# A change to a kernel

A Trainium2 kernel in raw Bass. Each change is traced through the code before it is run; then its result is given, and at the end why.

## The inputs

From the reference program:

~~~python
D_MODEL = 1024
BATCH = 1
SEQ = 2048
DEPTH = 1
N_MIXERS = 2
N_POOL_LAYERS = (DEPTH + N_MIXERS - 1) // N_MIXERS
N_LRU_LAYERS = DEPTH // N_MIXERS
N_META = 16
POOL_WINDOWS = (2, 4, 8, 16)
N_POOL_GROUPS = len(POOL_WINDOWS)
POOL_GROUP = D_MODEL // N_POOL_GROUPS
LRU_WIDTH = D_MODEL
LRU_HEADS = 4
LRU_HEAD_DIM = LRU_WIDTH // LRU_HEADS
LRU_C = 8.0
CONV_WIDTH = 4
CONV_LEFT = 1
N_DIRS = 2
N_EXPERTS = 16
CAPACITY_FACTOR = 2
D_EXPERT = 2048
RMS_EPS = 1e-6
kernel_name = "hybrid_pool_rglru_ec_moe_encoder"
_drawn_inputs = setup_inputs
def setup_inputs(seed: int = 0) -> dict:
    key = jax.random.key(seed)
    ks = jax.random.split(key, 20)
    f32 = jnp.float32
    nrm = lambda k, s: jax.random.normal(k, s, f32)
    R, H, hd = LRU_WIDTH, LRU_HEADS, LRU_HEAD_DIM
    a8 = jax.random.uniform(ks[12], (N_LRU_LAYERS, N_DIRS, R), f32, 0.9, 0.999)
    s = a8 ** (1.0 / LRU_C)
    lam = jnp.log(s) - jnp.log1p(-s)
    return {
        "x": nrm(ks[0], (BATCH, SEQ, D_MODEL)),
        "meta_tokens": nrm(ks[1], (N_META, D_MODEL)),
        "norm_mix": 1.0 + 0.02 * nrm(ks[2], (DEPTH, D_MODEL)),
        "norm_ffn": 1.0 + 0.02 * nrm(ks[3], (DEPTH, D_MODEL)),
        "norm_final": 1.0 + 0.02 * nrm(ks[4], (D_MODEL,)),
        "pool_w": nrm(ks[5], (N_POOL_LAYERS, N_POOL_GROUPS, POOL_GROUP, POOL_GROUP)) * POOL_GROUP ** -0.5,
        "pool_scale": 1.0 + 0.02 * nrm(ks[6], (N_POOL_LAYERS, D_MODEL)),
        "lru_w_in": nrm(ks[7], (N_LRU_LAYERS, D_MODEL, 2 * R)) * D_MODEL ** -0.5,
        "lru_conv_w": nrm(ks[8], (N_LRU_LAYERS, CONV_WIDTH, R)) * CONV_WIDTH ** -0.5,
        "lru_conv_b": 0.01 * nrm(ks[9], (N_LRU_LAYERS, R)),
        "lru_w_gates": nrm(ks[10], (N_LRU_LAYERS, N_DIRS, 2, H, hd, hd)) * hd ** -0.5,
        "lru_b_gates": 0.01 * nrm(ks[11], (N_LRU_LAYERS, N_DIRS, 2, H, hd)),
        "lru_lambda": lam,
        "lru_w_out": nrm(ks[13], (N_LRU_LAYERS, R, D_MODEL)) * R ** -0.5,
        "router_w": nrm(ks[14], (DEPTH, D_MODEL, N_EXPERTS)) * D_MODEL ** -0.5,
        "moe_w_gate": nrm(ks[15], (DEPTH, N_EXPERTS, D_MODEL, D_EXPERT)) * D_MODEL ** -0.5,
        "moe_w_up": nrm(ks[16], (DEPTH, N_EXPERTS, D_MODEL, D_EXPERT)) * D_MODEL ** -0.5,
        "moe_w_down": nrm(ks[17], (DEPTH, N_EXPERTS, D_EXPERT, D_MODEL)) * D_EXPERT ** -0.5,
    }
def setup_inputs(seed=0):
    import zlib
    import numpy as np
    out = dict(_drawn_inputs(seed))
    spreads = {}
    factors = {'meta_tokens': 6.924,
     'norm_mix': 3.501,
     'norm_ffn': 4.969,
     'norm_final': 2.862,
     'pool_scale': 3.45}
    for name, (base, spread) in spreads.items():
        noise = np.random.default_rng([zlib.crc32(name.encode()), seed]).standard_normal(out[name].shape)
        drawn = base * np.exp(spread * noise) if base else spread * noise
        out[name] = __import__('jax').numpy.asarray(drawn.astype(out[name].dtype))
    for name, factor in factors.items():
        out[name] = (out[name] * factor).astype(out[name].dtype)
    return out
~~~

## The kernel

This version passes the check below. Parts that the changes do not touch are left out, as marked.

~~~python
from contextlib import ExitStack
import numpy as np
import concourse.bass as bass
from concourse import mybir
D = 1024
SEQ = 2048
META = 16
T = SEQ + META
NE = 16
CAP = 2 * T // NE
F = 2048
WINDOWS = (2, 4, 8, 16)
G = len(WINDOWS)
GD = D // G
EPS = 1e-6
P = 128
KD = D // P
KF = F // P
HALO = 8
STEP = P - 2 * HALO
NT = -(-(T - 2 * HALO) // STEP)
LAST = T - P
NC24 = 24
NEG_SLOT = -1000.0
SLOT0 = CAP // 2
NBITS = 30
TOK_BLOCKS = ((0, 128), (128, 128), (256, CAP - 256))
def tile_start(c):
    return min(STEP * c, LAST)
def tile_valid(c):
    lo = 0 if c == 0 else (HALO if c < NT - 1 else tile_start(NT - 2) + P - HALO - LAST)
    hi = P if c == NT - 1 else P - HALO
    return lo, hi
def constant_columns():
    cols = {}
    at = 0
    for name, n in (("pool", 3 * G * P), ("ident", P), ("tri", P), ("same_expert", P), ("first", NE),
                    ("slots", CAP), ("reset", NE * NT), ("valid", NT), ("valid_m1", NT),
                    ("tok_hi", NT), ("tok_lo", NT), ("bits", NBITS + 1)):
        cols[name] = (at, at + n)
        at += n
    return cols, at
def constants():
    cols, n = constant_columns()
    a = np.zeros((P, n), np.float32)
    def put(name, v):
        a[:, cols[name][0]:cols[name][1]] = np.asarray(v, np.float32).reshape(P, -1)
    pool = np.zeros((P, 3, G, P), np.float64)
# ... lines 49 to 56 left out
    put("pool", pool)
    put("ident", np.eye(P))
    k = np.arange(P)
    put("tri", k[:, None] < k[None, :])
    put("same_expert", (k[:, None] % NE) == (k[None, :] % NE))
    put("first", k[:, None] == np.arange(NE)[None, :])
    put("slots", np.broadcast_to(np.arange(CAP) - SLOT0, (P, CAP)))
    reset = np.ones((P, NE, NT))
    reset[:, :, 0] = 0
    put("reset", reset)
    valid = np.zeros((P, NT))
# ... lines 68 to 73 left out
    put("valid_m1", valid - 1)
    put("tok_hi", tok // 16)
    put("tok_lo", tok % 16)
    put("bits", np.broadcast_to(np.array([2.0 ** (NBITS - 1 - b) for b in range(NBITS)] + [0.0]),
                                (P, NBITS + 1)))
    return a
def encoder_kernel(nc: bass.Bass, x, meta_tokens, norm_mix, norm_ffn, norm_final, pool_w, pool_scale,
                   router_w, moe_w_gate, moe_w_up, moe_w_down, consts, out):
    f32, f32r = mybir.dt.float32, mybir.dt.float32r
    bf16, i32 = mybir.dt.bfloat16, mybir.dt.int32
    ALU = mybir.AluOpType
    ACT = mybir.ActivationFunctionType
    AX = mybir.AxisListType
    ds = bass.ds
    cols, NCONST = constant_columns()
    POOL_COLS = cols["pool"][1]
    h_acc = nc.dram_tensor("h_acc", [T, D], f32, kind="Internal").ap()
    u_rows = nc.dram_tensor("u_rows", [T, D], f32, kind="Internal").ap()
# ... lines 92 to 96 left out
    with ctx:
        def sb(name, shape, dt, where=ctx):
            return where.enter_context(nc.sbuf_tensor(name, shape, dt))
        def sem(name):
            return ctx.enter_context(nc.semaphore(name))
        raw = sb("raw", [P, 4, 8 * 256], f32)
        w_hi = sb("w_hi", [P, 4, 8, P], f32r)
        w_lo = sb("w_lo", [P, 4, 8, P], f32r)
# ... lines 105 to 107 left out
        slot = sb("slot", [P, NE + 1, 20], f32)
        vals = sb("vals", [P, NE + 1, 20, 5], bf16)
        listed = sb("listed", [P, 3, 5], f32)
        eps = sb("eps", [P, 1], f32)
        carrier = sb("carrier", [P, 2], f32)
        phase12 = ExitStack()
        cst = sb("cst", [P, NCONST], f32, phase12)
# ... lines 115 to 136 left out
        phase2 = ExitStack()
        lg = sb("lg", [P, NT, NE], f32, phase2)
        peak = sb("peak", [P, NT], f32, phase2)
        total = sb("total", [P, NT], f32, phase2)
        aff = sb("aff", [P, NC24, NE], f32, phase2)
        aff_t = sb("aff_t", [P, 3 * P], f32, phase2)
        above = sb("above", [P, 3 * P], f32, phase2)
        count = sb("count", [P, 1], f32, phase2)
        bits_i = sb("bits_i", [P, NBITS + 1], i32, phase2)
        miss = sb("miss", [P, 1], i32, phase2)
        cand = sb("cand", [P, 1], i32, phase2)
        thr_diag = sb("thr_diag", [P, NE], f32, phase2)
        thr = sb("thr", [P, NE], f32, phase2)
        picked = sb("picked", [P, 2, NT, NE], bf16, phase2)
        tile_tot = sb("tile_tot", [P, 2, NE, NT], f32, phase2)
        tile_cum = sb("tile_cum", [P, 2, NE, NT], f32, phase2)
        need = sb("need", [P, NE], f32, phase2)
        rank = sb("rank", [P, 2, NE, NT], f32, phase2)
        chosen = sb("chosen", [P, NE, NT], f32, phase2)
        place = sb("place", [P, NE, NT], f32, phase2)
        rest = sb("rest", [P, NE, NT], f32, phase2)
        phase2.close()
        phase12.close()
        idx = sb("idx", [P, 3], i32)
# ... lines 161 to 165 left out
        picks = sb("picks", [P, 20, CAP], bf16)
# ... lines 167 to 175 left out
        bank = ctx.enter_context(nc.psum_tensor("bank", [P, 8, 512], f32))
        def const(name):
            a, b = cols[name]
            return cst[:, a:b]
        def quarter_view(s, half):
            return raw[:, s, :].rearrange("p (k f) -> p k f", k=8)[:, :, half * P:(half + 1) * P]
        def two_banks(b):
            return bank[:, b:b + 2, :].rearrange("p a b -> p (a b)")
        loaded_pool = sem("loaded_pool")
        loaded_pw = sem("loaded_pw")
        loaded_c = sem("loaded_c")
# ... lines 187 to 194 left out
        setup_p = sem("setup_p")
# ... lines 196 to 211 left out
        route_v = sem("route_v")
        shifted = sem("shifted")
        exped = sem("exped")
        aff_turned = sem("aff_turned")
        aff_t_done = sem("aff_t_done")
        counted = sem("counted")
        summed = sem("summed")
        thr_ready = sem("thr_ready")
        thr_spread = sem("thr_spread")
        picked_done = sem("picked_done")
        prefixed = sem("prefixed")
        split_hi = sem("split_hi")
        split_lo = sem("split_lo")
        picks_done = sem("picks_done")
# ... lines 226 to 246 left out
        fin_loaded = [sem(f"fin_loaded{s}") for s in range(4)]
        fin_stored = [sem(f"fin_stored{s}") for s in range(4)]
        block = ctx.enter_context(nc.Block())
        SMALL = 5
        QE = 48
        NFIN = SEQ // P
        FIRST, TURNS, BODY = 3, 3, 4
        def upto(i0, j, a):
            return i0 + a + 1 + BODY * j
        def turn(i0, j, a, ring):
            return (i0 + a) // ring + 1 + (BODY // ring) * j
        @block.sync
        def _(sp):
            def load_tile(t, s, rows=None):
                src = x2[ds(STEP * t - META, P), :] if rows is None else rows
                sp.dma_start(h_in[:, s, :], src).then_inc(loaded_h[s], 16)
            sp.dma_start(h_in[0:META, 0, :], meta_tokens).then_inc(loaded_h[0], 16)
            sp.dma_start(h_in[META:P, 0, :], x2[0:P - META, :]).then_inc(loaded_h[0], 16)
            sp.dma_start(cst[:, 0:POOL_COLS], consts[:, 0:POOL_COLS]).then_inc(loaded_pool, 16)
            sp.dma_start(pw[:], pool_w[0].rearrange("g (k p) d -> p (g k) d", p=P)).then_inc(loaded_pw, 16)
            sp.dma_start(pscale[:], pool_scale[0].partition_broadcast(P)).then_inc(loaded_pw, 16)
# ... lines 268 to 270 left out
            load_tile(2, 2)
            sp.dma_start(nffn[:], norm_ffn[0].partition_broadcast(P)).then_inc(loaded_c, 16)
            sp.dma_start(rw[:], router_w[0].rearrange("(k p) e -> p k e", p=P)).then_inc(loaded_c, 16)
            sp.dma_start(ident[:], consts[:, cols["ident"][0]:cols["ident"][1]]).then_inc(loaded_c, 16)
            load_tile(3, 3)
            sp.dma_start(cst[:, POOL_COLS:], consts[:, POOL_COLS:]).then_inc(loaded_c, 16)
            sp.dma_start(nfin[:], norm_final.partition_broadcast(P)).then_inc(loaded_c, 16)
            def tile_out(i0, j, load=None):
                if isinstance(j, int):
                    lo, hi = tile_valid(i0)
                    row0 = tile_start(i0)
                else:
                    lo, hi = HALO, P - HALO
                    row0 = STEP * i0 + (BODY * STEP) * j
                s = i0 % 2
                sp.wait_ge(mixed, upto(i0, j, 0))
                sp.dma_start(h_acc[ds(row0 + lo, hi - lo), :], h_mid[lo:hi, s, :]).then_inc(stored_h[s], 16)
                if load is not None:
                    load(i0 + 4 + BODY * j, i0 % 4)
                sp.wait_ge(normed, upto(i0, j, 0))
                sp.dma_start(u_rows[ds(row0 + lo, hi - lo), :], u_out[lo:hi, s, :]).then_inc(stored_u[s], 16)
            def load_last_tile(t, s):
                load_tile(t, s, x2[LAST - META:SEQ, :])
# ... lines 294 to 298 left out
            def load_piece(view, e, c, s, down=False):
                src = view[e, :, :, c * 256:(c + 1) * 256] if not down else view
                sp.dma_start(raw[:, s, :].rearrange("p (k f) -> p k f", k=8), src).then_inc(loaded_w[s], 16)
            for n, view in enumerate((gate_v, up_v, gate_v, up_v)):
                load_piece(view, 0, n // 2, n)
            for i in range(FIRST - 1 + BODY * TURNS, NT):
                tile_out(i, 0, load_last_tile if i + 4 == NT - 1 else None)
            def gate_up_pieces(e, col, at):
                for n, view in enumerate((gate_v, up_v, gate_v, up_v)):
                    sp.wait_ge(split_lo, at + 2 * n)
                    src = view[ds(e, 1), :, :, ds(col + 256 * (n // 2), 256)]
                    sp.dma_start(raw[:, n, :].rearrange("p (k f) -> p k f", k=8),
                                 src.rearrange("o p k f -> (o p) k f"))\
                      .then_inc(loaded_w[n], 16)
            def expert_pieces(n):
                with sp.Fori(1, 4) as b:
                    gate_up_pieces(n, 512 * b, QE * n + 8 * b - 6)
                for m in range(8):
                    sp.wait_ge(split_lo, QE * n + 32 + 2 * m - 6)
                    src = down_v[ds(n, 1), :, (m % 2) * 8:(m % 2) * 8 + 8, (m // 2) * 256:(m // 2) * 256 + 256]
                    sp.dma_start(raw[:, m % 4, :].rearrange("p (k f) -> p k f", k=8),
                                 src.rearrange("o p k f -> (o p) k f"))\
                      .then_inc(loaded_w[m % 4], 16)
# ... lines 322 to 325 left out
            for n, view in enumerate((gate_v, up_v)):
                sp.wait_ge(split_lo, QE * NE - 6 + 2 * n)
                load_piece(view, 0, 0, n)
            sp.wait_ge(scattered, 48 * NE)
            sp.wait_ge(split_lo, QE * NE + 3)
            def load_final(r, s):
                sp.dma_start(raw[:, s, 0:D], h_acc[ds(512 * r + META + P * s, P), :]).then_inc(fin_loaded[s], 16)
            def store_final(r, s):
                sp.wait_ge(fin_scaled, 4 * r + s + 1)
                sp.dma_start(out[0, ds(512 * r + P * s, P), :], raw[:, s, D:2 * D]).then_inc(fin_stored[s], 16)
            for s in range(4):
                load_final(0, s)
# ... lines 338 to 346 left out
        def _(pool):
            nc.gpsimd.memset(carrier[:], 0.0).then_inc(carrier_set, 1)
            pool.wait_ge(carrier_set, 1)
            nc.gpsimd.memset(ones[:], 1.0).then_inc(setup_p, 1)
            nc.gpsimd.memset(ones_b[:], 1.0).then_inc(setup_p, 1)
            nc.gpsimd.memset(slot[:], NEG_SLOT).then_inc(setup_p, 1)
            nc.gpsimd.memset(vals[:], 0.0).then_inc(setup_p, 1)
            nc.gpsimd.memset(listed[:], 0.0).then_inc(setup_p, 1)
            pool.wait_ge(loaded_c, 16 * SMALL)
            nc.gpsimd.tensor_copy(tri_b[:], const("tri")).then_inc(setup_p, 1)
            nc.gpsimd.tensor_copy(iota[:], const("slots")).then_inc(setup_p, 1)
            def carry_wait():
                nc.gpsimd.tensor_tensor(carrier[:, 0:1], carrier[:, 1:2], carrier[:, 1:2], ALU.mult)\
                  .then_inc(carrier_set, 1)
            def gather():
                for b, (_, n) in enumerate(TOK_BLOCKS):
                    pool.indirect_dma_start(x_rows[0:n, b, :], None, u_rows,
                                            bass.IndirectOffsetOnAxis(ap=idx[0:n, b:b + 1], axis=0))\
                        .then_inc(gathered, 16)
            for s in range(2):
                tiles = len(range(s, NT, 2))
                pool.wait_ge(stored_u[s], 16 * tiles)
                pool.wait_ge(stored_h[s], 16 * tiles)
            pool.wait_ge(list_v, 5)
            gather()
            with pool.Fori(0, NE) as n:
                pool.wait_ge(list_v, 5 * n + 10)
                pool.wait_ge(carrier_set, 2 * n + 1)
                pool.wait_ge(x_turned, 8 * n + 8)
                carry_wait()
                gather()
                pool.wait_ge(y_rows_done, 6 * n + 6)
                pool.wait_ge(list_kept, 2 * n + 2)
                pool.wait_ge(carrier_set, 2 * n + 2)
                pool.wait_ge(scattered, 48 * n)
                carry_wait()
                for b, (_, k) in enumerate(TOK_BLOCKS):
# ... lines 384 to 387 left out
        def _(act):
            def root(dst, src, done):
                nc.scalar.activation(dst, src, ACT.Sqrt, bias=eps[:, 0:1], scale=1.0 / D).then_inc(done, 1)
            nc.scalar.preload_act_table(ACT.Sqrt)
            act.wait_ge(setup_v, 1)
            def square_in(i0, j, a):
                s = (i0 + a) % 4
                act.wait_ge(loaded_h[s], 16 * turn(i0, j, a, 4) + (16 if s == 0 else 0))
                if upto(i0, 0, a - 4) > 0:
                    act.wait_ge(rooted1, upto(i0, j, a - 4))
                nc.scalar.activation(squares[:], h_in[:, s, :], ACT.Square,
                                     accum_out=ss1[:, s:s + 1]).then_inc(squared1, 1)
                act.wait_ge(squared1, upto(i0, j, a))
                root(rms1[:, s:s + 1], ss1[:, s:s + 1], rooted1)
            def step(i0, j):
                def here(a):
                    return i0 + a in range(NT) or not isinstance(j, int)
# ... lines 405 to 441 left out
            def split_ahead(n, block, q):
                a = q + 3
                piece = a // 2
                act.wait_ge(loaded_w[piece % 4], 16 * (piece // 4 + 1) + 16 * (6 * n + block))
                act.wait_ge(quarters, QE * n + 8 * block + a - 3)
                nc.scalar.activation(w_hi[:, a % 4], quarter_view(piece % 4, a % 2), ACT.Copy)\
                  .then_inc(split_hi, 1)
            def round_x(k, done):
                act.wait_ge(x_turned, done)
                nc.scalar.activation(x_hi[:, k], bank[:, 4 + k % 4, 0:CAP], ACT.Copy).then_inc(x_hi_done, 1)
# ... lines 452 to 498 left out
        def _(dve):
            nc.vector.memset(eps[:], EPS).then_inc(setup_v, 1)
            def make_band(i0, j, a):
                s = (i0 + a) % 4
                kind = 1 if not isinstance(j, int) else {0: 0, NT - 1: 2}.get(i0 + a, 1)
                dve.wait_ge(rooted1, upto(i0, j, a))
                nc.vector.reciprocal(inv1[:, s:s + 1], rms1[:, s:s + 1]).then_inc(inverted1, 1)
                dve.wait_ge(inverted1, upto(i0, j, a))
                if upto(i0, 0, a - 2) > 0:
                    dve.wait_ge(pooled, upto(i0, j, a - 2))
                nc.vector.tensor_scalar(band[:, s % 2, :], const("pool")[:, kind * G * P:(kind + 1) * G * P],
                                        inv1[:, s:s + 1], None, ALU.mult).then_inc(banded, 1)
            def step(i0, j):
                def here(a):
                    return i0 + a in range(NT) or not isinstance(j, int)
# ... lines 514 to 542 left out
            for k in range(KD):
                g = k // 2
                nc.vector.scalar_tensor_tensor(out=pw[:, k, :], in0=pw[:, k, :], scalar=nmix[:, k:k + 1],
                                               in1=pscale[:, g * GD:(g + 1) * GD], op0=ALU.mult,
                                               op1=ALU.mult).then_inc(weights_scaled, 1)
            for k in range(0, KD, 4):
                dve.wait_ge(weights_hi, k // 4 + 1)
                nc.vector.tensor_tensor(pw_lo[:, k:k + 4], pw[:, k:k + 4], pw_hi[:, k:k + 4].bitcast(f32),
                                        ALU.subtract).then_inc(pw_split, 1)
            for i in range(-1, FIRST):
                if i == 1:
                    dve.wait_ge(loaded_c, 16 * SMALL)
                step(i, 0)
            with dve.Fori(0, TURNS) as j:
# ... lines 557 to 560 left out
            chain = [0]
            def link(ins):
                chain[0] += 1
                ins.then_inc(route_v, 1)
                dve.wait_ge(route_v, chain[0])
            def over_experts(ap):
                return ap.unsqueeze(2).broadcast_to([P, NT, NE])
            def by_expert(ap):
                return ap.rearrange("p c e -> p e c")
            dve.wait_ge(setup_p, 7)
            dve.wait_ge(routed, NT)
            logits = bank[:, 6, 0:NT * NE].rearrange("p (c e) -> p c e", e=NE)
            link(nc.vector.memset(aff[:], -1.0))
            link(nc.vector.tensor_reduce(peak[:], logits, AX.X, ALU.max))
            nc.vector.tensor_tensor(lg[:], logits, over_experts(peak[:]), ALU.subtract).then_inc(shifted, 1)
            link(nc.vector.tensor_copy(bits_i[:], const("bits")))
            link(nc.vector.tensor_copy(cand[:], bits_i[:, 0:1]))
            dve.wait_ge(exped, 1)
            link(nc.vector.tensor_reduce(total[:], lg[:], AX.X, ALU.add))
            link(nc.vector.reciprocal(total[:], total[:]))
            link(nc.vector.tensor_tensor(lg[:], lg[:], over_experts(total[:]), ALU.mult))
            link(nc.vector.tensor_tensor(lg[:], lg[:], over_experts(const("valid")), ALU.mult))
            nc.vector.tensor_tensor(aff[:, 0:NT, :], lg[:], over_experts(const("valid_m1")), ALU.add)\
              .then_inc(aff_turned, 1)
            dve.wait_ge(aff_t_done, 1)
            link(nc.vector.tensor_copy(aff_t[:], bank[:, 7, 0:3 * P]))
            with dve.Fori(0, NBITS) as b:
                dve.wait_ge(route_v, b + chain[0])
                nc.vector.tensor_scalar(above[:], aff_t[:], cand[:, 0:1].bitcast(f32), None, ALU.is_ge,
                                        ALU.add, accum_out=count[:, 0:1]).then_inc(counted, 1)
                dve.wait_ge(summed, b + 1)
                nc.vector.tensor_scalar(miss[:], bank[:, 5, 0:1], CAP - 0.5, const("bits")[:, ds(b, 1)],
                                        ALU.is_lt, ALU.mult).then_inc(thr_ready, 1)
                dve.wait_ge(thr_ready, b + 1)
                nc.vector.scalar_tensor_tensor(out=cand[:], in0=cand[:], scalar=bits_i[:, ds(b + 1, 1)],
                                               in1=miss[:], op0=ALU.bitwise_xor,
                                               op1=ALU.bitwise_xor).then_inc(route_v, 1)
            chain[0] += NBITS
            dve.wait_ge(route_v, chain[0])
            nc.vector.tensor_scalar(thr_diag[:], const("first"), cand[:, 0:1].bitcast(f32), None, ALU.mult)\
              .then_inc(thr_ready, 1)
            dve.wait_ge(thr_spread, 1)
            link(nc.vector.tensor_copy(thr[:], bank[:, 5, 0:NE]))
            thr_b = thr[:].unsqueeze(1).broadcast_to([P, NT, NE])
            nc.vector.tensor_tensor(picked[:, 0], aff[:, 0:NT, :], thr_b, ALU.is_gt).then_inc(picked_done, 1)
            nc.vector.tensor_tensor(picked[:, 1], aff[:, 0:NT, :], thr_b, ALU.is_equal).then_inc(picked_done, 1)
            part_of = [vals[:, 0:NE, 0:NT, 2 + k].rearrange("p e c -> p c e") for k in range(3)]
            link(nc.vector.tensor_copy(part_of[0], aff[:, 0:NT, :]))
            link(nc.vector.tensor_tensor(lg[:], aff[:, 0:NT, :], part_of[0], ALU.subtract))
            link(nc.vector.tensor_copy(part_of[1], lg[:]))
            link(nc.vector.tensor_tensor(lg[:], lg[:], part_of[1], ALU.subtract))
            link(nc.vector.tensor_copy(part_of[2], lg[:]))
            for k, name in enumerate(("tok_hi", "tok_lo")):
                link(nc.vector.tensor_copy(vals[:, 0:NE, 0:NT, k],
                                           const(name).unsqueeze(1).broadcast_to([P, NE, NT])))
            dve.wait_ge(prefixed, 4)
            for k in range(2):
                pre = bank[:, k, 0:NT * NE].rearrange("p (c e) -> p e c", e=NE)
                tot = bank[:, 2 + k, 0:NT * NE].rearrange("p (c e) -> p e c", e=NE)
                link(nc.vector.tensor_copy(tile_tot[:, k], tot))
                link(nc.vector.tensor_tensor_scan(tile_cum[:, k].rearrange("p e c -> p (e c)"), const("reset"),
                                                  tile_tot[:, k].rearrange("p e c -> p (e c)"), 0.0,
                                                  ALU.mult, ALU.add))
                link(nc.vector.tensor_tensor(rank[:, k], tile_cum[:, k], tile_tot[:, k], ALU.subtract))
                link(nc.vector.tensor_tensor(rank[:, k], pre, rank[:, k], ALU.add))
            link(nc.vector.tensor_scalar(need[:], tile_cum[:, 0, :, NT - 1], -1.0, float(CAP), ALU.mult, ALU.add))
            need_b = need[:].unsqueeze(2).broadcast_to([P, NE, NT])
            link(nc.vector.tensor_tensor(chosen[:], rank[:, 1], need_b, ALU.is_lt))
            link(nc.vector.tensor_tensor(chosen[:], chosen[:], by_expert(picked[:, 1]), ALU.mult))
            link(nc.vector.tensor_tensor(chosen[:], chosen[:], by_expert(picked[:, 0]), ALU.add))
            link(nc.vector.tensor_tensor(place[:], rank[:, 1], need_b, ALU.min))
            link(nc.vector.tensor_tensor(place[:], place[:], rank[:, 0], ALU.add))
            link(nc.vector.scalar_tensor_tensor(out=place[:], in0=place[:], scalar=-NEG_SLOT - SLOT0,
                                                in1=chosen[:], op0=ALU.add, op1=ALU.mult))
            link(nc.vector.tensor_scalar(slot[:, 0:NE, 0:NT], place[:], NEG_SLOT, None, ALU.add))
            def pick(e, c0):
                for c in range(5):
                    src = slot[:, ds(e, 1), ds(c0 + c, 1)].rearrange("p a b -> p (a b)")
                    nc.vector.tensor_scalar(picks[:, ds(c0 + c, 1), :], iota[:].unsqueeze(1), src, None,
                                            ALU.is_equal).then_inc(picks_done, 1)
            def read_list(m):
                dve.wait_ge(listed_ps, m + 1)
                nc.vector.tensor_copy(listed[:, 0:2], bank[:, 6, 0:10].rearrange("p (b v) -> p b v", v=5))\
                  .then_inc(list_v, 1)
                nc.vector.tensor_copy(listed[0:2, 2], bank[0:2, 6, 10:15]).then_inc(list_v, 1)
                dve.wait_ge(list_v, 5 * m + 2)
                nc.vector.tensor_tensor(part[:], listed[:, :, 4], listed[:, :, 3], ALU.add).then_inc(list_v, 1)
                dve.wait_ge(gathered, 48 * m)
                nc.vector.scalar_tensor_tensor(out=idx[:], in0=listed[:, :, 0], scalar=16.0,
                                               in1=listed[:, :, 1], op0=ALU.mult, op1=ALU.add)\
                  .then_inc(list_v, 1)
                dve.wait_ge(list_v, 5 * m + 4)
                nc.vector.tensor_tensor(gates[:], part[:], listed[:, :, 2], ALU.add).then_inc(list_v, 1)
            def split_rest(q, a):
                dve.wait_ge(split_hi, q + 1)
                nc.vector.tensor_tensor(w_lo[:, a % 4], quarter_view(a // 2 % 4, a % 2),
                                        w_hi[:, a % 4].bitcast(f32), ALU.subtract).then_inc(split_lo, 1)
            def rest_of_x(k, count_):
                dve.wait_ge(x_hi_done, count_)
                nc.vector.tensor_tensor(x_lo[:, k], bank[:, 4 + k % 4, 0:CAP], x_hi[:, k].bitcast(f32),
                                        ALU.subtract).then_inc(x_lo_done, 1)
            for a in range(3):
                split_rest(a, a)
            for c0 in (0, 5, 10, 15):
                pick(0, c0)
            read_list(0)
            for k in range(KD):
                rest_of_x(k, k + 1)
            with dve.Fori(0, NE) as n:
                with dve.Fori(0, 4) as b:
                    for q in range(8):
                        fc = 2 * (q // 4) + q % 2
                        if q % 4 >= 2:
                            dve.wait_ge(quarters, QE * n + 8 * b + q + 1)
                            dve.wait_ge(silu_done, KF * n + 4 * b + fc + 1)
                            nc.vector.tensor_tensor(hid[:, fc % 2], silu[:, fc], bank[:, q % 4, 0:CAP],
                                                    ALU.mult).then_inc(hid_done, 1)
                        split_rest(QE * n + 8 * b + q + 3, q + 3)
                        if q % 4 >= 2:
# ... lines 680 to 709 left out
        def _(pe):
            def mm(dst, lhs, rhs, start, stop):
                return nc.tensor.matmul(dst, lhs, rhs, start=start, stop=stop)
            def turn_block(dst, src):
                n = src.shape[0]
                return nc.tensor.matmul(dst, src, ident[0:n, 0:n], is_transpose=True, start=True, stop=True)
            def step(i0, j):
                def here(a):
                    return i0 + a in range(NT) or not isinstance(j, int)
# ... lines 719 to 757 left out
            for i in range(-1, FIRST):
                if i == 2:
                    pe.wait_ge(loaded_c, 16 * SMALL)
                step(i, 0)
            with pe.Fori(0, TURNS) as j:
                for r in range(BODY):
                    step(FIRST + r, j)
            for i in range(FIRST + BODY * TURNS, NT + 3):
                step(i, 0)
            pe.wait_ge(setup_p, 7)
            pe.wait_ge(aff_turned, 1)
            for b in range(3):
                last = turn_block(bank[:, 7, b * P:(b + 1) * P],
                                  aff[:, 8 * b:8 * b + 8, :].rearrange("p c e -> p (c e)"))
            last.then_inc(aff_t_done, 1)
            with pe.Fori(0, NBITS) as b:
                pe.wait_ge(counted, b + 1)
                mm(bank[:, 5, 0:1], const("same_expert"), count[:, 0:1], True, True).then_inc(summed, 1)
            pe.wait_ge(thr_ready, NBITS + 1)
            mm(bank[:, 5, 0:NE], ones[:], thr_diag[:], True, True).then_inc(thr_spread, 1)
            for k in range(2):
                pe.wait_ge(picked_done, k + 1)
                src = picked[:, k].rearrange("p c e -> p (c e)")
                mm(bank[:, k, 0:NT * NE], tri_b[:], src, True, True).then_inc(prefixed, 1)
                mm(bank[:, 2 + k, 0:NT * NE], ones_b[:], src, True, True).then_inc(prefixed, 1)
            def make_list(e, m):
                pe.wait_ge(picks_done, 20 * m + 20)
                pe.wait_ge(y_rows_done, 6 * m if isinstance(m, int) else 6 * m - 6)
                for b, (s0, n) in enumerate(TOK_BLOCKS):
                    for c in range(NT):
                        v = vals[:, ds(e, 1), c, :].rearrange("p a v -> p (a v)")
                        last = mm(bank[0:n, 6, 5 * b:5 * b + 5], picks[:, c, s0:s0 + n], v, c == 0, c == NT - 1)
                last.then_inc(listed_ps, 1)
            def turn_x(k, m):
                if k < 4:
                    if k == 2:
                        pe.wait_ge(list_v, 5 * m + 2)
                else:
                    pe.wait_ge(x_lo_done, 8 * m + k - 3)
                for b, (s0, n) in enumerate(TOK_BLOCKS):
                    last = turn_block(bank[:, 4 + k % 4, s0:s0 + n], x_rows[0:n, b, k * P:(k + 1) * P])
                last.then_inc(x_turned, 1)
            def products(dst, slot4, rhs_hi, rhs_lo, start, stop):
                for k in range(8):
                    mm(dst, w_hi[:, slot4, k], rhs_hi[:, k], start and k == 0, False)
                    mm(dst, w_hi[:, slot4, k], rhs_lo[:, k], False, False)
                    last = mm(dst, w_lo[:, slot4, k], rhs_hi[:, k], False, stop and k == 7)
                return last
            make_list(0, 0)
            pe.wait_ge(gathered, 48)
            for k in range(KD):
                turn_x(k, 0)
            with pe.Fori(0, NE) as n:
                with pe.Fori(0, 4) as b:
                    done = KF * n + 4 * b
                    for q in range(8):
                        fc = 2 * (q // 4) + q % 2
                        pe.wait_ge(split_lo, QE * n + 8 * b + q + 1)
                        dst = bank[:, q % 4, 0:CAP]
                        if q == 0:
# ... lines 818 to 824 left out
                for q in range(16):
                    m = 2 * (q // 4) + q % 2
                    first_half = q % 4 < 2
                    pe.wait_ge(split_lo, QE * n + 32 + q + 1)
                    pe.wait_ge(hid_lo_done, KF * n + (8 if q < 2 else KF))
                    if first_half:
# ... lines 831 to 856 left out
_INS = ["x", "meta_tokens", "norm_mix", "norm_ffn", "norm_final", "pool_w", "pool_scale", "router_w",
        "moe_w_gate", "moe_w_up", "moe_w_down"]
def kernel(**inputs):
# ... lines 860 to 863 left out
    for name in _INS:
        a = np.ascontiguousarray(inputs[name])
        arrays[f"in_{name}"] = a
        args.append(nc.dram_tensor(f"in_{name}", a.shape, mybir.dt.from_np(a.dtype), kind="ExternalInput").ap())
    table = constants()
    arrays["in_consts"] = table
    args.append(nc.dram_tensor("in_consts", table.shape, mybir.dt.float32, kind="ExternalInput").ap())
    args.append(nc.dram_tensor("out_0", (1, SEQ, D), mybir.dt.float32, kind="ExternalOutput").ap())
# ... lines 872 to 875 left out
~~~

## The check

Each version is built for the chip and then run in the instruction-level simulator with its race detector on. The run must end, and the outputs must be finite and agree with the reference within bounds. A version can fail by a data race, a semaphore race, a deadlock, NaN or inf, wrong values, a read of memory that it has not written, or a refusal by the build. The simulator fills memory that was never written with NaN and refuses most reads of bytes that still belong to an earlier tile.

## Change 1, to the kernel above

~~~diff
--- before.py
+++ after.py
@@ -24,6 +24,7 @@
 NEG_SLOT = -1000.0
 SLOT0 = CAP // 2
 NBITS = 30
+PAIRS = NBITS // 2
 TOK_BLOCKS = ((0, 128), (128, 128), (256, CAP - 256))
 def tile_start(c):
     return min(STEP * c, LAST)
@@ -36,7 +37,7 @@
     at = 0
     for name, n in (("pool", 3 * G * P), ("ident", P), ("tri", P), ("same_expert", P), ("first", NE),
                     ("slots", CAP), ("reset", NE * NT), ("valid", NT), ("valid_m1", NT),
-                    ("tok_hi", NT), ("tok_lo", NT), ("bits", NBITS + 1)):
+                    ("tok_hi", NT), ("tok_lo", NT), ("worth", 3 * PAIRS), ("offsets", 4 * (PAIRS + 1))):
         cols[name] = (at, at + n)
         at += n
     return cols, at
@@ -57,7 +58,7 @@
     put("pool", pool)
     put("ident", np.eye(P))
     k = np.arange(P)
-    put("tri", k[:, None] < k[None, :])
+    put("tri", -(k[:, None] >= k[None, :]).astype(np.float32))
     put("same_expert", (k[:, None] % NE) == (k[None, :] % NE))
     put("first", k[:, None] == np.arange(NE)[None, :])
     put("slots", np.broadcast_to(np.arange(CAP) - SLOT0, (P, CAP)))
@@ -74,8 +75,9 @@
     put("valid_m1", valid - 1)
     put("tok_hi", tok // 16)
     put("tok_lo", tok % 16)
-    put("bits", np.broadcast_to(np.array([2.0 ** (NBITS - 1 - b) for b in range(NBITS)] + [0.0]),
-                                (P, NBITS + 1)))
+    low = 4.0 ** np.arange(PAIRS - 1, -1, -1)
+    put("worth", np.broadcast_to(low[:, None] * [1, 3, 1], (P, PAIRS, 3)))
+    put("offsets", np.broadcast_to(np.append(low, 0)[:, None] * [0, 1, 2, 3], (P, PAIRS + 1, 4)))
     return a
 def encoder_kernel(nc: bass.Bass, x, meta_tokens, norm_mix, norm_ffn, norm_final, pool_w, pool_scale,
                    router_w, moe_w_gate, moe_w_up, moe_w_down, consts, out):
@@ -108,6 +110,13 @@
         slot = sb("slot", [P, NE + 1, 20], f32)
         vals = sb("vals", [P, NE + 1, 20, 5], bf16)
         listed = sb("listed", [P, 3, 5], f32)
+        picked = sb("picked", [P, 2, NE, NT], bf16)
+        tile_cum = sb("tile_cum", [P, 2, NE, NT], f32)
+        need = sb("need", [P, NE], f32)
+        rank = sb("rank", [P, 2, NE, NT], f32)
+        chosen = sb("chosen", [P, NE, NT], f32)
+        place = sb("place", [P, NE, NT], f32)
+        reset = sb("reset", [P, NE * NT], f32)
         eps = sb("eps", [P, 1], f32)
         carrier = sb("carrier", [P, 2], f32)
         phase12 = ExitStack()
@@ -140,21 +149,15 @@
         total = sb("total", [P, NT], f32, phase2)
         aff = sb("aff", [P, NC24, NE], f32, phase2)
         aff_t = sb("aff_t", [P, 3 * P], f32, phase2)
-        above = sb("above", [P, 3 * P], f32, phase2)
-        count = sb("count", [P, 1], f32, phase2)
-        bits_i = sb("bits_i", [P, NBITS + 1], i32, phase2)
-        miss = sb("miss", [P, 1], i32, phase2)
-        cand = sb("cand", [P, 1], i32, phase2)
+        above = sb("above", [P, 3, 3 * P], f32, phase2)
+        count = sb("count", [P, 3], f32, phase2)
+        offsets = sb("offsets", [P, 4 * (PAIRS + 1)], i32, phase2)
+        flips = sb("flips", [P, 3], i32, phase2)
+        base = sb("base", [P, 1], i32, phase2)
+        cand = sb("cand", [P, 4], i32, phase2)
         thr_diag = sb("thr_diag", [P, NE], f32, phase2)
         thr = sb("thr", [P, NE], f32, phase2)
-        picked = sb("picked", [P, 2, NT, NE], bf16, phase2)
-        tile_tot = sb("tile_tot", [P, 2, NE, NT], f32, phase2)
-        tile_cum = sb("tile_cum", [P, 2, NE, NT], f32, phase2)
-        need = sb("need", [P, NE], f32, phase2)
-        rank = sb("rank", [P, 2, NE, NT], f32, phase2)
-        chosen = sb("chosen", [P, NE, NT], f32, phase2)
-        place = sb("place", [P, NE, NT], f32, phase2)
-        rest = sb("rest", [P, NE, NT], f32, phase2)
+        rest = sb("rest", [P, NT, NE], f32, phase2)
         phase2.close()
         phase12.close()
         idx = sb("idx", [P, 3], i32)
@@ -219,6 +222,7 @@
         thr_ready = sem("thr_ready")
         thr_spread = sem("thr_spread")
         picked_done = sem("picked_done")
+        vals_done = sem("vals_done")
         prefixed = sem("prefixed")
         split_hi = sem("split_hi")
         split_lo = sem("split_lo")
@@ -247,7 +251,7 @@
         fin_loaded = [sem(f"fin_loaded{s}") for s in range(4)]
         fin_stored = [sem(f"fin_stored{s}") for s in range(4)]
         block = ctx.enter_context(nc.Block())
-        SMALL = 5
+        SMALL = 6
         QE = 48
         NFIN = SEQ // P
         FIRST, TURNS, BODY = 3, 3, 4
@@ -273,6 +277,7 @@
             sp.dma_start(rw[:], router_w[0].rearrange("(k p) e -> p k e", p=P)).then_inc(loaded_c, 16)
             sp.dma_start(ident[:], consts[:, cols["ident"][0]:cols["ident"][1]]).then_inc(loaded_c, 16)
             load_tile(3, 3)
+            sp.dma_start(reset[:], consts[:, cols["reset"][0]:cols["reset"][1]]).then_inc(loaded_c, 16)
             sp.dma_start(cst[:, POOL_COLS:], consts[:, POOL_COLS:]).then_inc(loaded_c, 16)
             sp.dma_start(nfin[:], norm_final.partition_broadcast(P)).then_inc(loaded_c, 16)
             def tile_out(i0, j, load=None):
@@ -355,6 +360,10 @@
             pool.wait_ge(loaded_c, 16 * SMALL)
             nc.gpsimd.tensor_copy(tri_b[:], const("tri")).then_inc(setup_p, 1)
             nc.gpsimd.tensor_copy(iota[:], const("slots")).then_inc(setup_p, 1)
+            pool.wait_ge(setup_p, 7)
+            for k, name in enumerate(("tok_hi", "tok_lo")):
+                nc.gpsimd.tensor_copy(vals[:, 0:NE, 0:NT, k],
+                                      const(name).unsqueeze(1).broadcast_to([P, NE, NT])).then_inc(vals_done, 1)
             def carry_wait():
                 nc.gpsimd.tensor_tensor(carrier[:, 0:1], carrier[:, 1:2], carrier[:, 1:2], ALU.mult)\
                   .then_inc(carrier_set, 1)
@@ -363,6 +372,20 @@
                     pool.indirect_dma_start(x_rows[0:n, b, :], None, u_rows,
                                             bass.IndirectOffsetOnAxis(ap=idx[0:n, b:b + 1], axis=0))\
                         .then_inc(gathered, 16)
+            for a in range(3):
+                pool.wait_ge(split_hi, a + 1)
+                nc.gpsimd.tensor_tensor(w_lo[:, a], quarter_view(a // 2, a % 2), w_hi[:, a].bitcast(f32),
+                                        ALU.subtract).then_inc(split_lo, 1)
+            pool.wait_ge(aff_turned, 1)
+            src = aff[:, 0:NT, :]
+            for k in range(3):
+                dst = vals[:, 0:NE, 0:NT, 2 + k].rearrange("p e c -> p c e")
+                nc.gpsimd.tensor_copy(dst, src).then_inc(vals_done, 1)
+                if k < 2:
+                    pool.wait_ge(vals_done, 3 + 2 * k)
+                    nc.gpsimd.tensor_tensor(rest[:], src, dst, ALU.subtract).then_inc(vals_done, 1)
+                    pool.wait_ge(vals_done, 4 + 2 * k)
+                    src = rest[:]
             for s in range(2):
                 tiles = len(range(s, NT, 2))
                 pool.wait_ge(stored_u[s], 16 * tiles)
@@ -570,69 +593,72 @@
             dve.wait_ge(setup_p, 7)
             dve.wait_ge(routed, NT)
             logits = bank[:, 6, 0:NT * NE].rearrange("p (c e) -> p c e", e=NE)
-            link(nc.vector.memset(aff[:], -1.0))
             link(nc.vector.tensor_reduce(peak[:], logits, AX.X, ALU.max))
             nc.vector.tensor_tensor(lg[:], logits, over_experts(peak[:]), ALU.subtract).then_inc(shifted, 1)
-            link(nc.vector.tensor_copy(bits_i[:], const("bits")))
-            link(nc.vector.tensor_copy(cand[:], bits_i[:, 0:1]))
+            link(nc.vector.memset(aff[:, NT:NC24, :], -1.0))
+            link(nc.vector.tensor_copy(offsets[:], const("offsets")))
+            link(nc.vector.tensor_copy(cand[:], offsets[:, 0:4]))
             dve.wait_ge(exped, 1)
             link(nc.vector.tensor_reduce(total[:], lg[:], AX.X, ALU.add))
             link(nc.vector.reciprocal(total[:], total[:]))
+            link(nc.vector.tensor_tensor(total[:], total[:], const("valid"), ALU.mult))
             link(nc.vector.tensor_tensor(lg[:], lg[:], over_experts(total[:]), ALU.mult))
-            link(nc.vector.tensor_tensor(lg[:], lg[:], over_experts(const("valid")), ALU.mult))
             nc.vector.tensor_tensor(aff[:, 0:NT, :], lg[:], over_experts(const("valid_m1")), ALU.add)\
               .then_inc(aff_turned, 1)
             dve.wait_ge(aff_t_done, 1)
             link(nc.vector.tensor_copy(aff_t[:], bank[:, 7, 0:3 * P]))
-            with dve.Fori(0, NBITS) as b:
-                dve.wait_ge(route_v, b + chain[0])
-                nc.vector.tensor_scalar(above[:], aff_t[:], cand[:, 0:1].bitcast(f32), None, ALU.is_ge,
-                                        ALU.add, accum_out=count[:, 0:1]).then_inc(counted, 1)
+            with dve.Fori(0, PAIRS) as b:
+                dve.wait_ge(route_v, 2 * b + chain[0])
+                for k in range(3):
+                    nc.vector.tensor_scalar(above[:, k], aff_t[:], cand[:, k + 1:k + 2].bitcast(f32), None,
+                                            ALU.is_ge, ALU.add, accum_out=count[:, k:k + 1]).then_inc(counted, 1)
                 dve.wait_ge(summed, b + 1)
-                nc.vector.tensor_scalar(miss[:], bank[:, 5, 0:1], CAP - 0.5, const("bits")[:, ds(b, 1)],
-                                        ALU.is_lt, ALU.mult).then_inc(thr_ready, 1)
+                nc.vector.scalar_tensor_tensor(out=flips[:], in0=bank[:, 5, 0:3], scalar=CAP - 0.5,
+                                               in1=const("worth")[:, ds(3 * b, 3)], op0=ALU.is_ge,
+                                               op1=ALU.mult).then_inc(thr_ready, 1)
                 dve.wait_ge(thr_ready, b + 1)
-                nc.vector.scalar_tensor_tensor(out=cand[:], in0=cand[:], scalar=bits_i[:, ds(b + 1, 1)],
-                                               in1=miss[:], op0=ALU.bitwise_xor,
+                nc.vector.scalar_tensor_tensor(out=base[:], in0=cand[:, 0:1], scalar=flips[:, 0:1],
+                                               in1=flips[:, 1:2], op0=ALU.bitwise_xor,
                                                op1=ALU.bitwise_xor).then_inc(route_v, 1)
-            chain[0] += NBITS
+                dve.wait_ge(route_v, 2 * b + chain[0] + 1)
+                nc.vector.scalar_tensor_tensor(out=cand[:], in0=offsets[:, ds(4 * b + 4, 4)],
+                                               scalar=base[:, 0:1], in1=flips[:, 2:3].broadcast_to([P, 4]),
+                                               op0=ALU.bitwise_xor, op1=ALU.bitwise_xor).then_inc(route_v, 1)
+            chain[0] += 2 * PAIRS
             dve.wait_ge(route_v, chain[0])
             nc.vector.tensor_scalar(thr_diag[:], const("first"), cand[:, 0:1].bitcast(f32), None, ALU.mult)\
               .then_inc(thr_ready, 1)
             dve.wait_ge(thr_spread, 1)
             link(nc.vector.tensor_copy(thr[:], bank[:, 5, 0:NE]))
-            thr_b = thr[:].unsqueeze(1).broadcast_to([P, NT, NE])
-            nc.vector.tensor_tensor(picked[:, 0], aff[:, 0:NT, :], thr_b, ALU.is_gt).then_inc(picked_done, 1)
-            nc.vector.tensor_tensor(picked[:, 1], aff[:, 0:NT, :], thr_b, ALU.is_equal).then_inc(picked_done, 1)
-            part_of = [vals[:, 0:NE, 0:NT, 2 + k].rearrange("p e c -> p c e") for k in range(3)]
-            link(nc.vector.tensor_copy(part_of[0], aff[:, 0:NT, :]))
-            link(nc.vector.tensor_tensor(lg[:], aff[:, 0:NT, :], part_of[0], ALU.subtract))
-            link(nc.vector.tensor_copy(part_of[1], lg[:]))
-            link(nc.vector.tensor_tensor(lg[:], lg[:], part_of[1], ALU.subtract))
-            link(nc.vector.tensor_copy(part_of[2], lg[:]))
-            for k, name in enumerate(("tok_hi", "tok_lo")):
-                link(nc.vector.tensor_copy(vals[:, 0:NE, 0:NT, k],
-                                           const(name).unsqueeze(1).broadcast_to([P, NE, NT])))
+            thr_b = thr[:].unsqueeze(2).broadcast_to([P, NE, NT])
+            nc.vector.tensor_tensor(picked[:, 0], by_expert(aff[:, 0:NT, :]), thr_b, ALU.is_gt)\
+              .then_inc(picked_done, 1)
+            nc.vector.tensor_tensor(picked[:, 1], by_expert(aff[:, 0:NT, :]), thr_b, ALU.is_equal)\
+              .then_inc(picked_done, 1)
+            def find_slots(e0, e1):
+                n = (e1 - e0) * NT
+                span = slice(e0 * NT, e1 * NT)
+                es = slice(e0, e1)
+                for k in range(2):
+                    link(nc.vector.tensor_tensor_scan(tile_cum[:, k, es].rearrange("p e c -> p (e c)"),
+                                                      reset[:, 0:n], bank[:, 2 + k, span], 0.0,
+                                                      ALU.mult, ALU.add))
+                for k in range(2):
+                    link(nc.vector.tensor_tensor(rank[:, k, es].rearrange("p e c -> p (e c)"), bank[:, k, span],
+                                                 tile_cum[:, k, es].rearrange("p e c -> p (e c)"), ALU.add))
+                link(nc.vector.tensor_scalar(need[:, es], tile_cum[:, 0, es, NT - 1], -1.0, float(CAP),
+                                             ALU.mult, ALU.add))
+                need_b = need[:, es].unsqueeze(2).broadcast_to([P, e1 - e0, NT])
+                link(nc.vector.tensor_tensor(chosen[:, es], rank[:, 1, es], need_b, ALU.is_lt))
+                link(nc.vector.tensor_tensor(chosen[:, es], chosen[:, es], picked[:, 1, es], ALU.mult))
+                link(nc.vector.tensor_tensor(chosen[:, es], chosen[:, es], picked[:, 0, es], ALU.add))
+                link(nc.vector.tensor_tensor(place[:, es], rank[:, 1, es], need_b, ALU.min))
+                link(nc.vector.tensor_tensor(place[:, es], place[:, es], rank[:, 0, es], ALU.add))
+                link(nc.vector.scalar_tensor_tensor(out=place[:, es], in0=place[:, es], scalar=-NEG_SLOT - SLOT0,
+                                                    in1=chosen[:, es], op0=ALU.add, op1=ALU.mult))
+                link(nc.vector.tensor_scalar(slot[:, es, 0:NT], place[:, es], NEG_SLOT, None, ALU.add))
             dve.wait_ge(prefixed, 4)
-            for k in range(2):
-                pre = bank[:, k, 0:NT * NE].rearrange("p (c e) -> p e c", e=NE)
-                tot = bank[:, 2 + k, 0:NT * NE].rearrange("p (c e) -> p e c", e=NE)
-                link(nc.vector.tensor_copy(tile_tot[:, k], tot))
-                link(nc.vector.tensor_tensor_scan(tile_cum[:, k].rearrange("p e c -> p (e c)"), const("reset"),
-                                                  tile_tot[:, k].rearrange("p e c -> p (e c)"), 0.0,
-                                                  ALU.mult, ALU.add))
-                link(nc.vector.tensor_tensor(rank[:, k], tile_cum[:, k], tile_tot[:, k], ALU.subtract))
-                link(nc.vector.tensor_tensor(rank[:, k], pre, rank[:, k], ALU.add))
-            link(nc.vector.tensor_scalar(need[:], tile_cum[:, 0, :, NT - 1], -1.0, float(CAP), ALU.mult, ALU.add))
-            need_b = need[:].unsqueeze(2).broadcast_to([P, NE, NT])
-            link(nc.vector.tensor_tensor(chosen[:], rank[:, 1], need_b, ALU.is_lt))
-            link(nc.vector.tensor_tensor(chosen[:], chosen[:], by_expert(picked[:, 1]), ALU.mult))
-            link(nc.vector.tensor_tensor(chosen[:], chosen[:], by_expert(picked[:, 0]), ALU.add))
-            link(nc.vector.tensor_tensor(place[:], rank[:, 1], need_b, ALU.min))
-            link(nc.vector.tensor_tensor(place[:], place[:], rank[:, 0], ALU.add))
-            link(nc.vector.scalar_tensor_tensor(out=place[:], in0=place[:], scalar=-NEG_SLOT - SLOT0,
-                                                in1=chosen[:], op0=ALU.add, op1=ALU.mult))
-            link(nc.vector.tensor_scalar(slot[:, 0:NE, 0:NT], place[:], NEG_SLOT, None, ALU.add))
+            find_slots(0, 1)
             def pick(e, c0):
                 for c in range(5):
                     src = slot[:, ds(e, 1), ds(c0 + c, 1)].rearrange("p a b -> p (a b)")
@@ -659,11 +685,11 @@
                 dve.wait_ge(x_hi_done, count_)
                 nc.vector.tensor_tensor(x_lo[:, k], bank[:, 4 + k % 4, 0:CAP], x_hi[:, k].bitcast(f32),
                                         ALU.subtract).then_inc(x_lo_done, 1)
-            for a in range(3):
-                split_rest(a, a)
+            dve.wait_ge(vals_done, 7)
             for c0 in (0, 5, 10, 15):
                 pick(0, c0)
             read_list(0)
+            find_slots(1, NE)
             for k in range(KD):
                 rest_of_x(k, k + 1)
             with dve.Fori(0, NE) as n:
@@ -770,21 +796,22 @@
                 last = turn_block(bank[:, 7, b * P:(b + 1) * P],
                                   aff[:, 8 * b:8 * b + 8, :].rearrange("p c e -> p (c e)"))
             last.then_inc(aff_t_done, 1)
-            with pe.Fori(0, NBITS) as b:
-                pe.wait_ge(counted, b + 1)
-                mm(bank[:, 5, 0:1], const("same_expert"), count[:, 0:1], True, True).then_inc(summed, 1)
-            pe.wait_ge(thr_ready, NBITS + 1)
+            with pe.Fori(0, PAIRS) as b:
+                pe.wait_ge(counted, 3 * b + 3)
+                mm(bank[:, 5, 0:3], const("same_expert"), count[:], True, True).then_inc(summed, 1)
+            pe.wait_ge(thr_ready, PAIRS + 1)
             mm(bank[:, 5, 0:NE], ones[:], thr_diag[:], True, True).then_inc(thr_spread, 1)
             for k in range(2):
                 pe.wait_ge(picked_done, k + 1)
-                src = picked[:, k].rearrange("p c e -> p (c e)")
+                src = picked[:, k].rearrange("p e c -> p (e c)")
                 mm(bank[:, k, 0:NT * NE], tri_b[:], src, True, True).then_inc(prefixed, 1)
                 mm(bank[:, 2 + k, 0:NT * NE], ones_b[:], src, True, True).then_inc(prefixed, 1)
             def make_list(e, m):
-                pe.wait_ge(picks_done, 20 * m + 20)
                 pe.wait_ge(y_rows_done, 6 * m if isinstance(m, int) else 6 * m - 6)
                 for b, (s0, n) in enumerate(TOK_BLOCKS):
                     for c in range(NT):
+                        if b == 0 and c % 5 == 0:
+                            pe.wait_ge(picks_done, 20 * m + c + 5)
                         v = vals[:, ds(e, 1), c, :].rearrange("p a v -> p (a v)")
                         last = mm(bank[0:n, 6, 5 * b:5 * b + 5], picks[:, c, s0:s0 + n], v, c == 0, c == NT - 1)
                 last.then_inc(listed_ps, 1)
@@ -803,6 +830,7 @@
                     mm(dst, w_hi[:, slot4, k], rhs_lo[:, k], False, False)
                     last = mm(dst, w_lo[:, slot4, k], rhs_hi[:, k], False, stop and k == 7)
                 return last
+            pe.wait_ge(vals_done, 7)
             make_list(0, 0)
             pe.wait_ge(gathered, 48)
             for k in range(KD):
~~~

### Trace

1. Hunks in order:
- `PAIRS`; the constant columns `bits` become `worth` (45) and `offsets` (64); `tri` gets a new sign and range.
- `picked`, `tile_cum`, `need`, `rank`, `chosen`, `place` and a new `reset` move to permanent SBUF. `above`, `count`, `cand` widen; `offsets`, `flips`, `base` are new.
- Semaphore `vals_done`; `SMALL` 5 to 6, with one more load.
- Pool takes over token parts, three `w_lo` splits and the score parts.
- DVE does two bits a trip, uses expert-major `picked`, and runs `find_slots` in two calls.
- PE multiplies `count[:]`, and waits on picks in fives.

2. Does `loaded_c` reach 96? The printed loads are `nffn`, `rw`, `ident`, `reset`, the rest of `cst`, and `nfin`: six times 16. The waits use `16 * SMALL` = 96. `reset` has 304 columns (NT = ceil(2048/112) = 19, times 16), and its source columns are 304. Closed.

3. Are the columns the right size? `low` has 15 entries, 4^14 to 1. `worth` is 15 x 3 = 45 and `offsets` 16 x 4 = 64, matching the declarations. All values are at most 3*2^28 and exact in fp32, so the copy into the int32 `offsets` is exact.

4. Does the search find the same threshold? At the first trip `cand` is 0, 1, 2, 3 times 2^28. Flips are worth 1, 3, 1 units. Counts fall as thresholds rise, so passing none gives 0, one gives 1, two give 1^3 = 2, three give 1^3^1 = 3. `base` is `cand[:, 0:1]` xor the first two flips; the next `cand` is offsets[4b+4:4b+8] xor `base` xor the third flip. At b = 7 the unit is 4^7 and the next offsets start at 32, the row of 4^6. At b = 14 the slice is 60:64, zeros, so every `cand` column is the final threshold. The largest pattern is below 2^30, a finite positive float.

5. Are the loop's semaphores right? `route_v` gains two a trip. The top wait is 2b plus the chain, the middle wait adds 1, and afterwards `chain[0] += 2 * PAIRS` adds 30. `counted` gains three; PE waits 3, 24 (b = 7), 45. `summed` b+1 and `thr_ready` b+1 match, and the final `thr_ready` is 16 = PAIRS+1. Could DVE overwrite `count` while PE reads it? The next write follows the `summed` wait. Could PE rewrite bank 5 under the DVE read? Its next matmul needs three more `counted`, issued after `route_v` has followed the waited `thr_ready`. The three counting instructions write separate `above[:, k]` and `count` columns. `flips` and `base` are rewritten only after the top wait.

6. Are the operands legal? `flips` has one PSUM input and one SBUF input. The xor instructions use int32 SBUF operands throughout, and the [P,1] scalar is int32. The scan and rank instructions each take one PSUM tensor. Pool's new instructions touch only SBUF: `raw`, `w_hi`, `w_lo`, `aff`, `rest`, `vals`, `cst`. The rule that GpSimd cannot access PSUM, from the Trainium skill's PSUM page, is kept.

7. Does the rank keep its value? The new `tri` gives minus the sum over k >= m. The inclusive tile scan adds all previous tiles plus this tile. Their sum is the previous tiles plus the rows k < m, exactly the old exclusive rank. The scan restarts on columns that are multiples of 19; for `find_slots(1, NE)` the span starts at 19 while `reset[:, 0:285]` starts with a zero, so expert 1 restarts properly. `picked` is now written as [NE, NT], multiplied as `(e c)` and read by the same span. Each tile total in banks 2 and 3 is already expert-major.

8. Are scores intact? `total` is multiplied by `valid` before scaling, so an invalid row becomes 0 plus -1. Only `aff[:, NT:NC24]` needs the memset; the final add writes the first 19. The memset is linked before `aff_turned`, so the PE transpose reads 24 written columns.

9. Pool's `vals_done`: two token copies give 2; copy 3, wait 3; subtract 4, wait 4; copy 5, wait 5; subtract 6, wait 6; copy 7. The literals 3+2k and 4+2k match. `setup_p` 7 precedes the token copies, so the memset of `vals` is finished. All operands keep their partitions, so the Q7 warning about other cores' partitions does not arise.

10. Can the early `w_lo` splits race or hang? Pool waits `split_hi` 1, 2, 3, each after ACT's read of loaded `raw`. Then it increments `split_lo` to 3. DVE's next is `split_rest(... + 3, q + 3)`, the fourth. Could it come before Pool's third? DVE waits `vals_done` 7, which Pool raises after those subtractions, and the skill states that GPSIMD is strict FIFO per Q7. SP's reload of slot 0 waits `split_lo` 2, both halves of the slot. ACT's call for the first three splits is partly left out; the old DVE waited for them before any pick, so they cannot depend on `x_turned`.

11. Does `picks`, which reuses closed phase memory, overwrite live bytes? DVE waits `vals_done` 7 before `pick(0, c0)`, which ends Pool's reads of `aff`, `rest` and `cst`. PE's reads of `tri_b`, `ones_b` and `picked` end by `prefixed` 4, waited before `find_slots(0, 1)`. The second call runs after picks and `idx` are written; it reads `reset`, `picked`, `rank`, `tile_cum`, `need`, `chosen` and `place` and writes `slot`, all permanent. It calls no `const(...)`. Closed.

12. Are banks 0 to 3 still whole for `find_slots(1, NE)`? In between PE writes bank 6 (list) and banks 4 to 7 (turns). Its turn k = 4 waits `x_lo_done` 1, which DVE raises in `rest_of_x` after the linked second call. The expert loop's first write to bank 0 comes later on PE. ACT's `round_x` reads banks 4 to 7 only. No collision.

13. Do partial pick waits release PE too early? c = 0, 5, 10, 15 wait for 5, 10, 15, 20; c = 18 is covered by 20, and later blocks b reuse those columns. `vals` is covered by PE's `vals_done` 7. For later experts bank 6 is written after five picks instead of twenty. The `y_rows_done` wait stays in front, and `rest_of_x` has finished with bank 6 once products have their `x_lo`. The PE call place in the loop is left out; DVE's FIFO puts `read_list` of the previous list before its `rest_of_x`. `pick(1, ...)` reads slots written by the second call, earlier on DVE.

14. Space: the permanent growth is 1216+2432+64+2432+1216+1216+1216 = 9792 bytes per partition, now also present in the expert phase. That total cannot be formed, as several allocations are left out (partly left out). The phase-two tensors shrink. `above` now extends over bytes formerly used later in the routing; what phase-one tensors, if any, lay there is not printed.

15. Weighing: no count or value disagrees. The riskiest access is the second `find_slots` reading banks 0 to 3 and its tables after picks have started; the permanent allocations and `pe.wait_ge(x_lo_done, 8 * m + k - 3)` close it. Remaining risks are unprinted space and the unprinted ACT order. The forecast is a pass.

Verdict before the run: it passes the check (chance of passing: 80 in 100).

### Result

The version passed the check.

## Why change 1 passed

A near version failed with a data race:

~~~text
RaceCondition: Single-core race (core 0)
WRITE(picks) without proper synchronization with prior op READ(cst) which is Pool instruction #13, but this WRITE is only synchronized with Pool instructions through #12.
Prior Instruction I-509 :  PL TensorCopy wait:S[setup_p]>=7 out=[dt.bfloat16@vals_set:[[1700, 128], [100, 16], [5, 19]]] in=[dt.float32@cst_set+2536:[[2683, 128], [0, 16], [1, 19]]]  update:S[vals_done]++1
[cut]
~~~

From that version to this one (the hunks that bear on the fault; 5 others are left out):

~~~diff
--- before.py
+++ after.py
@@ -684,4 +686,5 @@
                 nc.vector.tensor_tensor(x_lo[:, k], bank[:, 4 + k % 4, 0:CAP], x_hi[:, k].bitcast(f32),
                                         ALU.subtract).then_inc(x_lo_done, 1)
+            dve.wait_ge(vals_done, 7)
             for c0 in (0, 5, 10, 15):
                 pick(0, c0)
~~~

In the kernel before the change, DVE itself copied `tok_hi` and `tok_lo` into `vals` through `link(...)`, whose `dve.wait_ge(route_v, chain[0])` finished those `cst` reads before any `pick`. Change 1 moves the copies, and the score splitting that reads `aff` and `rest`, to Pool.

`cst` is released by `phase12.close()`, and `picks` is allocated afterwards over released bytes. The message confirms the overlap: it names WRITE(picks) against READ(cst) by Pool instruction #13, `TensorCopy` I-509, waiting on `setup_p` >= 7 and incrementing `vals_done`. The near version's picks were ordered only after Pool instructions through #12. In the printed hunk the only differing line is the missing `dve.wait_ge(vals_done, 7)`; five other hunks are not printed.

Pool raises `vals_done` twice for token parts, three times for score copies and twice for subtractions, 7 in all. Waiting for 7 before the picks therefore finishes all those reads. PE's own `pe.wait_ge(vals_done, 7)` precedes `make_list` and cannot hold back DVE's first picks, `pick(0, c0)`.

The deciding rule, that an overwrite on one engine needs a wait covering another engine's read of the same bytes, comes from the message. The architecture page agrees: engines synchronise only through semaphores. Removing only this wait from the passing version was not run. The simulator pass settles nothing about the chip.

The trace in hindsight. The forecast was right. Step 11 decided it: "DVE waits `vals_done` 7 before `pick(0, c0)`", and step 9's count of 2 + 3 + 2 = 7 supports it. The recount agrees: six `loaded_c` loads make 96, `counted` reaches 45, the final `thr_ready` is 16, and the permanent growth is 9792 bytes. The result settles for the build and simulator the doubts left in step 14 on space and in steps 10 and 13 on left-out ACT and PE lines. Step 10 inferred ACT's order from the passing DVE order, and step 13 leaned on an unprinted call place. Step 15 ranked the second `find_slots` as riskiest, while the near run shows the first picks over `cst` to be the break point.

To carry over. When reads of a released buffer move from one engine to another, check that the engine writing the tensor laid over those bytes waits, directly or through another engine, for the new reader's last increment; a wait held by a third engine's consumer does not by itself order that write.
